# A change to a kernel

A Trainium2 kernel in raw Bass. Each change is traced through the code before it is run; then its result is given, and at the end why.

## The inputs

From the reference program:

~~~python
D_MODEL = 1024
BATCH = 1
SEQ = 512
DEPTH = 2
N_A_LAYERS = DEPTH // 2
N_B_LAYERS = DEPTH - N_A_LAYERS
PLE_DIM = 256
D_FF = 4 * D_MODEL
NORM_EPS = 1e-6
RWKV_HEAD = 64
RWKV_HEADS = D_MODEL // RWKV_HEAD
DECAY_LORA = max(32, int(round(D_MODEL ** 0.5 * 1.8 / 32)) * 32)
AAA_LORA = max(32, int(round(D_MODEL ** 0.5 * 1.8 / 32)) * 32)
GATE_LORA = max(32, int(round(0.6 * D_MODEL ** 0.8 / 32)) * 32)
GN_EPS = 64e-5
DIFF_HEAD = 64
DIFF_HEADS = D_MODEL // (2 * DIFF_HEAD)
DIFF_QK = DIFF_HEADS * 2 * DIFF_HEAD
DIFF_V = DIFF_HEADS * 2 * DIFF_HEAD
Q_BLOCK = 128
N_BUCKETS = 32
MAX_DIST = 128
kernel_name = "yoco_rwkv7_diffattn_hybrid"
_drawn_inputs = setup_inputs
def setup_inputs(seed: int = 0) -> dict:
    key = jax.random.key(seed)
    ks = iter(jax.random.split(key, 40))
    nrm = lambda shape, s: jax.random.normal(next(ks), shape, jnp.float32) * s
    uni = lambda shape, lo, hi: jax.random.uniform(next(ks), shape, jnp.float32, lo, hi)
    D, NA, NB = D_MODEL, N_A_LAYERS, N_B_LAYERS
    return {
        "x": nrm((BATCH, SEQ, D), 1.0),
        "p": nrm((DEPTH, BATCH, SEQ, PLE_DIM), 1.0),
        "norm_g": 1.0 + nrm((DEPTH, 3, D), 0.05),
        "mlp_w1": nrm((DEPTH, D, D_FF), D ** -0.5),
        "mlp_w2": nrm((DEPTH, D_FF, D), D_FF ** -0.5),
        "ple_w_up": nrm((DEPTH, PLE_DIM, D), PLE_DIM ** -0.5),
        "ple_w_gate": nrm((DEPTH, D, D), D ** -0.5),
        "rwkv_mix": uni((NA, 6, D), 0.0, 1.0),
        "rwkv_w_rkvo": nrm((NA, 4, D, D), D ** -0.5),
        "rwkv_w0": uni((NA, D), -4.0, 1.0),
        "rwkv_w1": nrm((NA, D, DECAY_LORA), D ** -0.5),
        "rwkv_w2": nrm((NA, DECAY_LORA, D), 0.5 * DECAY_LORA ** -0.5),
        "rwkv_a0": nrm((NA, D), 0.1),
        "rwkv_a1": nrm((NA, D, AAA_LORA), D ** -0.5),
        "rwkv_a2": nrm((NA, AAA_LORA, D), AAA_LORA ** -0.5),
        "rwkv_g1": nrm((NA, D, GATE_LORA), D ** -0.5),
        "rwkv_g2": nrm((NA, GATE_LORA, D), GATE_LORA ** -0.5),
        "rwkv_k_k": 0.85 + nrm((NA, D), 0.05),
        "rwkv_k_a": 1.0 + nrm((NA, D), 0.05),
        "rwkv_r_k": nrm((NA, RWKV_HEADS, RWKV_HEAD), 0.1),
        "rwkv_ln_w": 1.0 + nrm((NA, D), 0.05),
        "rwkv_ln_b": nrm((NA, D), 0.02),
        "kv_norm_g": 1.0 + nrm((D,), 0.05),
        "w_k_shared": nrm((D, DIFF_QK), D ** -0.5),
        "w_v_shared": nrm((D, DIFF_V), D ** -0.5),
        "k_norm_g": 1.0 + nrm((DIFF_HEAD,), 0.05),
        "diff_w_q": nrm((NB, D, DIFF_QK), D ** -0.5),
        "diff_q_norm_g": 1.0 + nrm((NB, DIFF_HEAD), 0.05),
        "diff_lam": nrm((NB, 4, DIFF_HEAD), 0.1),
        "diff_subln_g": 1.0 + nrm((NB, 2 * DIFF_HEAD), 0.05),
        "diff_w_o": nrm((NB, DIFF_V, D), DIFF_V ** -0.5),
        "rel_bias": nrm((N_BUCKETS, DIFF_HEADS), 0.5),
    }
def setup_inputs(seed=0):
    import zlib
    import numpy as np
    out = dict(_drawn_inputs(seed))
    spreads = {}
    factors = {'rwkv_w1': 2.931,
     'rwkv_w2': 2.918,
     'rwkv_a0': 2.71,
     'rwkv_k_k': 4.864,
     'rwkv_ln_b': 4.792,
     'kv_norm_g': 2.918,
     'k_norm_g': 5.953,
     'diff_q_norm_g': 5.622,
     'diff_lam': 7.351,
     'diff_subln_g': 3.316}
    for name, (base, spread) in spreads.items():
        noise = np.random.default_rng([zlib.crc32(name.encode()), seed]).standard_normal(out[name].shape)
        drawn = base * np.exp(spread * noise) if base else spread * noise
        out[name] = __import__('jax').numpy.asarray(drawn.astype(out[name].dtype))
    for name, factor in factors.items():
        out[name] = (out[name] * factor).astype(out[name].dtype)
    return out
~~~

## The kernel

This version passes the check below. Parts that the changes do not touch are left out, as marked.

~~~python
import math
from contextlib import ExitStack
import numpy as np
import concourse.bass as bass
from concourse import mybir
F32 = mybir.dt.float32
F32R = mybir.dt.float32r
ALU = mybir.AluOpType
ACT = mybir.ActivationFunctionType
AX = mybir.AxisListType
P = 128
D = 1024
S = 512
CT = D // P
TT = S // P
FF = 4 * D
PLE = 256
HD = 64
CH = 64
QUAD = 4
NQ = CT * S // (CH * QUAD)
BL = 32
HALF = NQ // 2
BUCKETS, MAX_DIST = 32, 128
LAMBDA_INIT = 0.8 - 0.6 * math.exp(-0.3)
KAPPA = math.exp(-0.5)
# ... lines 27 to 29 left out
 V_W0, V_A0, V_KK, V_KA, V_LNW, V_LNB, V_RK) = range(20)
NV = 20
MIX_R, MIX_W, MIX_K, MIX_V, MIX_A, MIX_G = range(6)
# ... lines 33 to 41 left out
C_END = C_SEG + S
# ... lines 43 to 79 left out
class Link:
# ... lines 81 to 86 left out
        self.eng.wait_ge(self.sem, self.n)
# ... lines 88 to 100 stand in the diff
          rwkv_w2, rwkv_a0, rwkv_a1, rwkv_a2, rwkv_g1, rwkv_g2, rwkv_k_k, rwkv_k_a, rwkv_r_k, rwkv_ln_w,
          rwkv_ln_b, kv_norm_g, w_k_shared, w_v_shared, k_norm_g, diff_w_q, diff_q_norm_g, diff_lam,
          diff_subln_g, diff_w_o, rel_bias, consts, out):
    bias_rows = nc.dram_tensor("bias_rows", [8, 640], F32, kind="Internal").ap()
    ctx = ExitStack()
    with ctx:
# ... lines 107 to 109 left out
        def at(name, offset, shape, dtype=F32):
            size = int(np.prod(shape[1:])) * 4
            assert offset + size <= slab_bytes, (name, offset, size)
            return nc.alloc_sbuf_tensor_at(name, shape, dtype, offset=base + offset)
        W_RAW, W_HI, W_LO, XH, XL, XX = 0, 16384, 32768, 49152, 65536, 81920
        ST, HIDH, HIDL, RSTD, TMP, CST = 98816, 180736, 186880, 193024, 195072, 203264
        wraw = at("wraw", W_RAW, [P, 2, 2048])
        whi = at("whi", W_HI, [P, 2, 2048], F32R)
        wlo = at("wlo", W_LO, [P, 2, 2048], F32R)
        xh = at("xh", XH, [P, CT, S], F32R)
        xl = at("xl", XL, [P, CT, S], F32R)
# ... lines 121 to 130 stand in the diff
        cst = at("cst", CST, [P, C_END])
        PV = at("PV", CST + 4 * C_END, [P, CT, NV])
        small = at("small", CST + 4 * C_END + 4 * CT * NV, [P, 224])
        x_ss, x_rms = small[:, 4:8], small[:, 112:116]
        hv = small[:, 0:4]
        omka = small[:, 12:20]
# ... lines 137 to 140 left out
        lamw = small[:, 108:112]
        subg = small[:, 160:161]
        qk_gain = small[:, 161:162]
        one_col = small[:, 184:217]
        St = at("St", ST, [P, 5, CT, S])
        LW, R_, K_, A_, V_ = range(5)
# ... lines 147 to 153 left out
        prep_a = at("prep_a", HIDH, [P, S])
        prep_b = at("prep_b", HIDL, [P, S])
# ... lines 156 to 181 left out
        KT = at("KT", ST, [P, CT, S])
# ... lines 183 to 196 left out
        pb = [ctx.enter_context(nc.psum_tensor(f"pb{i}", [P, S], F32)) for i in range(8)]
# ... lines 198 to 203 left out
        dg_a = cst[:, None, C_DGA:C_DGA + BL].to_broadcast([P, NB, BL])
# ... lines 205 to 211 stand in the diff
            x_unit kv_mm kv_ev bt_mm bt_ev lo_ev vz0 vz1 vb0 vb1 ks_mm ll_ev x5_mm xb_ev t5_mm tt_ev
# ... lines 213 to 224 left out
        def vec(c, v):
            return PV[:, c, v:v + 1]
        def block_rows(w, m2):
            return w.rearrange("(k p) n -> p k n", p=P)[:, :, bass.ds(m2 * 256, 256)]
# ... lines 229 to 251 left out
            return tmp[:, 2 + i % 2, :] if i < 14 else q_last[i - 14][:, :]
# ... lines 253 to 259 stand in the diff
                sp.dma_start(xtok[:, t, :], x[0, t * P:(t + 1) * P, :]).then_inc(s.x_in[t], 16)
            raw = (s.raw0, s.raw1)
            def slot_free(n):
                sp.wait_ge(s.w_lo, n - 1)
            def load(n, par, parts):
                for dst, src in parts:
                    sp.dma_start(dst, src).then_inc(raw[par], 16)
            r0 = wraw[:, 0, :]
            r1 = wraw[:, 1, :]
            def cols(r, w, k=CT):
                return r[:, 0:k * w].rearrange("p (k n) -> p k n", n=w)
            w1v = rwkv_w1[0].rearrange("(k p) n -> p k n", p=P)
# ... lines 272 to 281 stand in the diff
                        sp.wait_ge(s.w_lo, n0 + 2 * i + h - 1)
                        v = block_rows(w, 2 * i + h)
                        for q in range(2):
                            sp.dma_start(cols(wraw[:, (n0 + h) % 2, :], 256)[:, 4 * q:4 * q + 4, :],
                                         v[:, 4 * q:4 * q + 4, :]).then_inc(raw[(n0 + h) % 2], 16)
            def mlp(layer, n0):
                for half in range(2):
# ... lines 289 to 297 left out
                    with sp.Fori(0, 4) as i:
                        for h in range(2):
                            sp.wait_ge(s.w_lo, m0 + 2 * i + h - 1)
                            rows = mlp_w2[layer][half * 2048 + h * 1024:half * 2048 + (h + 1) * 1024, :]
                            v = block_rows(rows, i)
                            for q in range(2):
                                sp.dma_start(cols(wraw[:, (m0 + h) % 2, :], 256)[:, 4 * q:4 * q + 4, :],
                                             v[:, 4 * q:4 * q + 4, :]).then_inc(raw[(m0 + h) % 2], 16)
                    if half == 0:
                        sp.wait_ge(s.hid_rdy, 32 * layer + 16)
                        sp.dma_start(ptok[:, :, :], p[layer, 0].rearrange("(t p) d -> p t d", p=P)).then_inc(s.p_in, 16)
            def up(layer, n):
                slot_free(n)
# ... lines 311 to 317 stand in the diff
            sp.dma_start(gn_c[:, :], consts[:, C_CEN:C_HOT]).then_inc(s.gnc_in, 16)
            for k in range(2):
                sp.wait_ge(s.y_mm[k], HALF)
            for t in range(TT):
                sp.dma_start(xtok2[:, t, :], x[0, t * P:(t + 1) * P, :]).then_inc(s.x2_in, 16)
# ... lines 323 to 350 left out
        def _(pool):
# ... lines 352 to 360 left out
            def low(n, par, rng, first):
                pool.wait_ge(s.w_hi, n + 1)
                if not first:
                    pool.wait_ge(s.pe_step, 8 * (n - 1))
                if rng.stop == 2048:
                    front = slice(0, 1024)
                    pool.tensor_tensor(wlo[:, par, front], wraw[:, par, front], whi[:, par, front].bitcast(F32),
                                       ALU.subtract)
# ... lines 369 to 389 stand in the diff
            def even_blocks(q):
# ... lines 391 to 438 left out
        def _(pe):
            mm = pe.matmul
            def three(o, n, w, xs, first, last):
                (wh, wl), (ah, al) = w, xs
                mm(o, wh, ah, start=first, stop=False)
                mm(o, wh, al, start=False, stop=False)
                return mm(o, wl, ah, start=False, stop=last)
            def wslice(par, c0):
                return whi[:, par, c0:c0 + P], wlo[:, par, c0:c0 + P]
            def xs(k):
                return xh[:, k, :], xl[:, k, :]
            pe.wait_ge(s.cst_in, 16)
            def input_turn(c, t):
                return mm(pb[c][:, t * P:(t + 1) * P], xtok[:, t, c * P:(c + 1) * P], rstd[:, t * P:(t + 1) * P],
# ... lines 453 to 468 stand in the diff
            ins.then_inc(s.x_tr, 1)
# ... lines 470 to 478 left out
            def shared_total_two():
                for m in range(2):
# ... lines 481 to 487 stand in the diff
                        pe.wait_ge(s.x_ready, x_base + k + 1)
# ... lines 489 to 523 stand in the diff
                    j = c % 4
                    mm(pb[4 + c // 4][32 * j:32 * j + 32, :], bones[:, 0:P:4], tmp[:, c % 2, :], start=True, stop=True)\
                        .then_inc(s.kk_ps, 1)
                return f
            def kk_spread(c):
                def f():
                    pe.wait_ge(s.kk_rs, 1 + c // 4)
                    if c >= 3:
                        pe.wait_ge(s.kn, KB_BEFORE[c])
                    r = slice(32 * (c % 4), 32 * (c % 4) + 32)
                    mm(pb[KB_BANK[c]][:, :], ex2[r, :], rstd[r, :], start=True, stop=True).then_inc(s.kb_ps, 1)
                return f
            def b_score(q):
                def f():
                    c0, t = units_of(q)
# ... lines 539 to 559 left out
            def two_scores(q):
                def f():
                    b_score(q)()
                    b_score(q + 1)()
                return f
            def kk_two(c):
                def f():
# ... lines 567 to 588 stand in the diff
# ... lines 589 to 603 left out
            def k_score(q, u):
                c0, t = units_of(q)
# ... lines 606 to 1095 left out
        def _(act):
            A = act.activation
            raw = (s.raw0, s.raw1)
# ... lines 1099 to 1101 left out
            for dst, src in ((vrows[0:6, :], norm_g.rearrange("a b n -> (a b) n")), (vrows[6:7, :], row(kv_norm_g)),
                             (vrows[7:13, :], rwkv_mix[0]), (vrows[13:14, :], rwkv_w0), (vrows[14:15, :], rwkv_a0),
# ... lines 1104 to 1111 stand in the diff
                if free is not None:
                    act.wait_ge(s.pe_step, free + k + 1)
                if gain is None:
                    A(xh[:, k, :], src, ACT.Copy).then_inc(s.x_hi, 1)
                else:
                    A(xh[:, k, :], src, ACT.Copy, scale=gain).then_inc(s.x_hi, 1)
# ... lines 1118 to 1122 left out
            for t in range(TT):
                act.wait_ge(s.x_in[t], 16)
                if t >= 2:
                    act.wait_ge(s.x_sq, t - 1)
                A(tmp[:, 2 * (t % 2):2 * (t % 2) + 2, :].rearrange("p a b -> p (a b)"), xtok[:, t, :], ACT.Square,
                  accum_out=x_ss[:, t:t + 1]).then_inc(s.x_sq, 1)
# ... lines 1129 to 1194 stand in the diff
                    act.wait_ge(s.kb_ps, 4)
                A(rstd[:, :], pb[4 + i][:, :], ACT.Sqrt, bias=eps_0).then_inc(s.kk_rt, 1)
            def decays(c):
                act.wait_ge(s.g_cum, 16)
                act.wait_ge(s.dec, 8)
                if 2 <= c < 6:
                    act.wait_ge(s.prep, c - 1)
                A(inverse_decay(c), St[:, R_, c, :], ACT.Exp, scale=KAPPA).then_inc(s.exps, 1)
                A(gC[:, c * 8:(c + 1) * 8], St[:, R_, c, CH - 1:S:CH], ACT.Exp, scale=-KAPPA).then_inc(s.exps, 1)
                act.wait_ge(s.exps, 3 * c + 2)
                A(St[:, R_, c, :], St[:, R_, c, :], ACT.Exp, scale=-KAPPA).then_inc(s.exps, 1)
            def raw_scores(q):
# ... lines 1207 to 1258 stand in the diff
                return t[:, :, :].rearrange("p u t -> p (u t)")
# ... lines 1260 to 1313 left out
            def square(c):
                if c == 0:
                    for x in range(2):
                        act.wait_ge(s.y_ev[x], NQ)
                    A(small[0:1, 180:181], small[0:1, 84:85], ACT.Sqrt)
                if c >= 4:
                    act.wait_ge(s.gn_ps, 1)
                A(y_square[c % 4], St[:, LW, c, :], ACT.Square).then_inc(s.gn_sq, 1)
# ... lines 1322 to 1361 left out
            def square(c, slot, src_sem, src_count):
                i = squares[0]
                squares[0] += 1
                act.wait_ge(src_sem, src_count)
                if i >= 2 and i not in (PE_SUMS, PE_SUMS + 1):
                    act.wait_ge(s.acc, added(i) if slot == 2 else added(i - 1))
                A(tmp[:, slot, :], X[:, c, 0:S], ACT.Square).then_inc(s.sq_rdy, 1)
# ... lines 1369 to 1544 left out
        def _(dve):
            link = Link(dve, s.vec_link)
            tt, stt, ts = dve.tensor_tensor, dve.scalar_tensor_tensor, dve.tensor_scalar
            dve.memset(eps_n, NORM_EPS).then_inc(s.vec_link, 1)
            dve.memset(eps_g, GN_EPS).then_inc(s.vec_link, 1)
            link.n = 2
# ... lines 1551 to 1582 stand in the diff
                for k in range(ahead):
                    mixed(k)
# ... lines 1585 to 1592 stand in the diff
                if z.stop:
# ... lines 1594 to 1601 stand in the diff
                for m, mix in ((0, MIX_W), (1, MIX_A)):
# ... lines 1603 to 1659 stand in the diff
                dve.reciprocal(rstd[:, :], rstd[:, :]).then_inc(s.kk_rs, 1)
            def prep(c):
                lw, k, a = (St[:, kind, c, :] for kind in (LW, K_, A_))
# ... lines 1663 to 1681 left out
            def r_tiles(b):
                dve.wait_ge(s.pe_step, 8 * (N_R + b + 1))
                for m in range(2):
                    c = 2 * b + m
                    dve.wait_ge(s.exps, 3 * c + 3)
# ... lines 1687 to 1693 stand in the diff
# ... lines 1694 to 1698 left out
# ... lines 1699 to 1705 stand in the diff
                prep(c)
            dve.wait_ge(s.prep, 8)
            dve.wait_ge(s.vec_link, link.n)
# ... lines 1709 to 2081 left out
~~~

## The check

Each version is built for the chip and then run in the instruction-level simulator with its race detector on. The run must end, and the outputs must be finite and agree with the reference within bounds. A version can fail by a data race, a semaphore race, a deadlock, NaN or inf, wrong values, a read of memory that it has not written, or a refusal by the build. The simulator fills memory that was never written with NaN and refuses most reads of bytes that still belong to an earlier tile.

## Change 1, to the kernel above

~~~diff
--- before.py
+++ after.py
@@ -88,13 +88,13 @@
     def __call__(self, ins):
         self.mark(ins)
         self.wait()
-N_W1, N_A1, N_G1, N_WA2, N_K, N_R, N_V, N_G2, N_WO = 0, 1, 2, 3, 4, 8, 12, 16, 17
+N_OLD, N_NEW, N_K0, N_K1, N_G1, N_WA2, N_K2, N_K3, N_R, N_V, N_G2, N_WO = 0, 1, 2, 3, 4, 5, 6, 7, 8, 12, 16, 17
 L_MLP = (21, 74)
 N_KS, N_VS, N_Q, N_DO = 58, 62, 66, 70
 N_ALL = 111
-X_W, X_A, X_G, X_K, X_R, X_V, X_Y, X_M0, X_P0, X_KV, X_Q, X_O, X_M1, X_P1 = (8 * i for i in range(14))
+X_H, X_K, X_G, X_R, X_V, X_Y, X_M0, X_P0, X_KV, X_Q, X_O, X_M1, X_P1 = (8 * i for i in range(13))
 PE_SUMS = 22
-DX_POOL = 5
+H_ACT, H_DVE = (0, 1, 3, 5, 7), (2, 4, 6)
 def added(i):
     return i if i <= PE_SUMS else max(PE_SUMS, i - 2)
 def trunk(nc, x, p, norm_g, mlp_w1, mlp_w2, ple_w_up, ple_w_gate, rwkv_mix, rwkv_w_rkvo, rwkv_w0, rwkv_w1,
@@ -121,10 +121,13 @@
         X = at("X", XX, [P, CT, S + 4])
         lora_h = at("lora_h", HIDH, [P, 3, S], F32R)
         lora_l = at("lora_l", HIDL, [P, 3, S], F32R)
-        rate_h = at("rate_h", ST + 2 * 16384 + 4 * 2048, [P, S], F32R)
-        rate_l = at("rate_l", ST + 2 * 16384 + 5 * 2048, [P, S], F32R)
-        wa_raw = at("wa_raw", ST + 16384 + 6 * 2048, [P, 1024])
-        wa_h = at("wa_h", ST + 2 * 16384 + 2 * 2048, [P, 1024], F32R)
+        lora_f = at("lora_f", HIDL, [P, 3, S])
+        hh = at("hh", ST, [P, CT, S + 4], F32R)
+        hl = at("hl", ST + 16512, [P, CT, S + 4], F32R)
+        rate_h = at("rate_h", ST + 3 * 16384 + 6 * 2048, [P, S], F32R)
+        rate_l = at("rate_l", ST + 3 * 16384 + 7 * 2048, [P, S], F32R)
+        wa_raw = at("wa_raw", ST + 3 * 16384 + 4 * 2048, [P, 1024])
+        wa_h = at("wa_h", ST + 2 * 16384 + 4 * 2048, [P, 1024], F32R)
         wa_l = at("wa_l", ST + 2 * 16384 + 6 * 2048, [P, 1024], F32R)
         rstd = at("rstd", RSTD, [P, S])
         tmp = at("tmp", TMP, [P, 4, S])
@@ -205,7 +208,7 @@
         dg_b = cst[:, None, C_DGB:C_DGB + BL].to_broadcast([P, NB, BL])
         tri_r = cst[:, None, C_TRS + CH:C_TRS + 2 * CH].to_broadcast([P, QUAD, CH])
         names = """gnc_in raw0 raw1 w_hi w_lo pe_step cst_in cst2_in x_in0 x_in1 x_in2 x_in3 rows_in hrows_in x2_in p_in lam_in hot_in
-            rel_in bvec_out strip_in out_st x_tr x_sq x_rt x_rs x_dg dx par_tr par_ev small_set gains lam_s lam_e
+            rel_in bvec_out strip_in out_st x_tr x_sq x_rt x_rs x_dg dx par_tr par_ev small_set edge_set w_sub gains lam_s lam_e
             h_ready h_act wa_in x_edge mix_b x_hi x_ready dx_v acc norm_ps norm_rt dense_a dense_v act_link vec_link pool_link
             w_mix lora_hi lora_rdy g_cum dec exps kk_sq kk_ps kk_rt kk_rs kb_ps kn prep
             bs_mm nl_raw nl_mask inv_ld inv_lk inv_d tdg
@@ -253,7 +256,9 @@
         def inverse_decay(c):
             return (prep_a, prep_b)[c % 2][:, :] if c < 6 else St[:, V_, c, :]
         def mix_place(i, k):
-            return k % 4 if i != 4 else 2 + k % 2
+            return 2 + k % 2 if i == 3 else k % 4
+        def h_made(k):
+            return (s.h_act, H_ACT.index(k) + 1) if k in H_ACT else (s.h_ready, H_DVE.index(k) + 1)
         @block.sync
         def _(sp):
             for t in range(TT):
@@ -272,10 +277,23 @@
             a1v = rwkv_a1[0].rearrange("(k p) n -> p k n", p=P)
             g1v = rwkv_g1[0].rearrange("(k p) n -> p k n", p=P)
             load(0, 0, [(cols(r0, P)[:, :, 0:64], w1v), (cols(r0, P)[:, :, 64:128], a1v)])
-            load(2, 1, [(cols(r1, 256)[:, :, 0:128], g1v[:, :, 0:128]),
-                        (cols(r1, 256)[:, :, 128:256], g1v[:, :, 32:160])])
+            def quarter(w, m2, par):
+                for q in range(2):
+                    sp.dma_start(cols(wraw[:, par, :], 256)[:, 4 * q:4 * q + 4, :],
+                                 block_rows(w, m2)[:, 4 * q:4 * q + 4, :]).then_inc(raw[par], 16)
+            key_w = rwkv_w_rkvo[0, 1]
+            quarter(key_w, 0, 1)
             sp.dma_start(wa_raw[0:64, :], rwkv_w2[0]).then_inc(s.wa_in, 16)
             sp.dma_start(wa_raw[64:128, :], rwkv_a2[0]).then_inc(s.wa_in, 16)
+            sp.wait_ge(s.w_lo, N_NEW + 1)
+            quarter(key_w, 1, 0)
+            sp.wait_ge(s.w_lo, N_K0 + 1)
+            load(N_G1, 1, [(cols(r1, 256)[:, :, 0:128], g1v[:, :, 0:128]),
+                           (cols(r1, 256)[:, :, 128:256], g1v[:, :, 32:160])])
+            sp.wait_ge(s.w_lo, N_K1 + 1)
+            quarter(key_w, 2, 0)
+            sp.wait_ge(s.w_lo, N_G1 + 1)
+            quarter(key_w, 3, 1)
             def square(w, n0):
                 with sp.Fori(0, 2) as i:
                     for h in range(2):
@@ -311,7 +329,6 @@
                 v = ple_w_up[layer].rearrange("(k p) n -> p k n", p=P)
                 dst = cols(wraw[:, n % 2, :], 1024, 2)
                 load(n, n % 2, [(dst[:, k:k + 1, :], v[:, k:k + 1, :]) for k in range(2)])
-            square(rwkv_w_rkvo[0, 1], N_K)
             square(rwkv_w_rkvo[0, 0], N_R)
             square(rwkv_w_rkvo[0, 2], N_V)
             sp.wait_ge(s.bt_mm, HALF // 2)
@@ -369,21 +386,23 @@
                     rng = slice(1024, 2048)
                 pool.tensor_tensor(wlo[:, par, rng], wraw[:, par, rng], whi[:, par, rng].bitcast(F32),
                                    ALU.subtract).then_inc(s.w_lo, 1)
-            low(0, 0, slice(0, 1024), True)
-            for k in range(DX_POOL):
-                pool.wait_ge(s.h_act if k % 2 else s.h_ready, k // 2 + 1)
-                if k == 0:
-                    pool.wait_ge(s.x_edge, 1)
+            pool.wait_ge(s.w_mix, 2)
+            pool.tensor_tensor(wraw[:, 0, 0:1024], wraw[:, 0, 0:1024], wraw[:, 0, 1024:2048], ALU.subtract).then_inc(s.w_sub, 1)
+            pool.wait_ge(s.x_edge, 1)
+            for k in range(CT):
+                pool.wait_ge(*h_made(k))
                 pool.tensor_tensor(St[:, V_, k, :], X[:, k, 3:3 + S], X[:, k, 4:4 + S], ALU.subtract).then_inc(s.dx, 1)
             def lows(n0, n1):
                 assert (n1 - n0) % 2 == 0
                 with pool.Fori(0, (n1 - n0) // 2) as i:
                     for h in range(2):
                         low(n0 + 2 * i + h, (n0 + h) % 2, slice(0, 2048), False)
-            pool.wait_ge(s.w_lo, N_K + 1)
-            pool.wait_ge(s.pe_step, 24)
-            low(N_K + 1, 1, slice(0, 2048), True)
-            lows(N_K + 2, N_V + 4)
+            pool.wait_ge(s.w_lo, N_WA2 + 1)
+            pool.wait_ge(s.pe_step, 8 * (N_K1 + 1))
+            low(N_K2, 0, slice(0, 2048), True)
+            pool.wait_ge(s.pe_step, 8 * (N_G1 + 1))
+            low(N_K3, 1, slice(0, 2048), True)
+            lows(N_R, N_V + 4)
             link = Link(pool, s.pool_link)
             pool.wait_ge(s.pe_step, 8 * N_G2)
             pool.tensor_copy(Xc[:, :, BL:CH], cst[:, None, C_QUAR:C_QUAR + BL].to_broadcast([P, QUAD, BL])).then_inc(s.x_unit, 1)
@@ -453,16 +472,16 @@
                           start=True, stop=True)
             for t in range(TT):
                 pe.wait_ge(s.x_dg, t + 1)
-                if t == 2:
+                for c in range(CT - 1):
+                    ins = input_turn(c, t)
+                    if t == TT - 1:
+                        ins.then_inc(s.x_tr, 1)
+                if t == TT - 2:
                     pe.wait_ge(s.rows_in, 160)
                     for k in range(CT):
                         pe.transpose(pb[7][:, k * NV:(k + 1) * NV], vrows[:, k * P:(k + 1) * P], ident[0:NV, 0:NV])
                     pe.wait_ge(s.hrows_in, 80)
                     pe.transpose(pb[7][:, CT * NV:CT * NV + 3], hrows[:, :], ident[0:3, 0:3]).then_inc(s.par_tr, 1)
-                for c in range(CT - 1):
-                    ins = input_turn(c, t)
-                    if t == TT - 1:
-                        ins.then_inc(s.x_tr, 1)
             pe.wait_ge(s.par_ev, 2)
             for t in range(TT):
                 ins = input_turn(CT - 1, t)
@@ -481,7 +500,7 @@
                     pe.wait_ge(s.sq_rdy, PE_SUMS + m + 1)
                     ins = mm(pb[4][:, :], ones, tmp[:, m, :], start=False, stop=m == 1)
                 ins.then_inc(s.norm_ps, 1)
-            def dense_block(n, par, pair, width=2, x_base=None, hook=None, rows=None):
+            def dense_block(n, par, pair, width=2, x_base=None, hook=None, src=xs):
                 pe.wait_ge(s.w_lo, n + 1)
                 for k in range(CT):
                     if x_base is not None:
@@ -489,35 +508,27 @@
                     if hook and k in hook:
                         hook[k]()
                     for m in range(width):
-                        ins = three(pb[2 * pair + m][:, :], n, wslice(par, k * P * width + m * P), xs(k),
+                        ins = three(pb[2 * pair + m][:, :], n, wslice(par, k * P * width + m * P), src(k),
                                     k == 0, k == CT - 1)
                     ins.then_inc(s.pe_step, 1)
-            pe.wait_ge(s.h_ready, 2)
-            pe.wait_ge(s.x_ready, 3)
-            for n, x_base in ((N_W1, X_W), (N_A1, X_A)):
+            def h_and_prev(c0):
+                return lambda k: (hh[:, k, c0:c0 + S], hl[:, k, c0:c0 + S])
+            pe.wait_ge(*h_made(0))
+            for n, c0 in ((N_OLD, 3), (N_NEW, 4)):
                 pe.wait_ge(s.w_lo, n + 1)
                 for k in range(CT):
-                    pe.wait_ge(s.x_ready, x_base + k + 1)
-                    three(pb[2][:, :], n, wslice(0, 1024 * n + k * P), xs(k), n == N_W1 and k == 0, n == N_A1 and k == CT - 1)\
-                        .then_inc(s.pe_step, 1)
-            pe.wait_ge(s.h_act, 1)
-            dense_block(2, 1, 0, 2, X_G)
-            pe.wait_ge(s.w_lo, 4)
-            pe.wait_ge(s.lora_rdy, 4)
-            for g in range(8):
-                if g == 0:
-                    pe.wait_ge(s.dense_a, 2)
-                elif g == 1:
-                    pe.wait_ge(s.dense_a, 4)
-                else:
-                    pe.wait_ge(s.dense_a, 4 + 2 * (g - 1))
-                pair = 1 - g % 2
-                low_rank = (lora_h[:, 0, :], lora_l[:, 0, :]) if g < 4 else (rate_h[:, :], rate_l[:, :])
-                for m in range(2):
-                    c = (2 * g + m) % 8
-                    w = (wa_h[:, c * P:(c + 1) * P], wa_l[:, c * P:(c + 1) * P])
-                    ins = three(pb[2 * pair + m][:, :], 3, w, low_rank, True, True)
-                ins.then_inc(s.pe_step, 1)
+                    pe.wait_ge(s.x_ready, X_H + k + 1)
+                    three(pb[0][:, :], n, wslice(0, 1024 * (1 - n) + k * P), h_and_prev(c0)(k), n == N_OLD and k == 0,
+                          n == N_NEW and k == CT - 1).then_inc(s.pe_step, 1)
+            for k in (4, 5):
+                pe.wait_ge(*h_made(k))
+            dense_block(N_K0, 1, 2, 2, X_K)
+            for k in (2, 3):
+                pe.wait_ge(*h_made(k))
+            dense_block(N_K1, 0, 1)
+            pe.wait_ge(s.dense_a, 2)
+            pe.wait_ge(*h_made(1))
+            dense_block(N_G1, 1, 0, 2, X_G, None, h_and_prev(4))
             def kk_total(c):
                 def f():
                     pe.wait_ge(s.kk_sq, c + 1)
@@ -567,22 +578,35 @@
                     kk_spread(c)()
                     kk_spread(c + 1)()
                 return f
-            hooks = {1: {3: kk_total(0), 4: kk_total(1)}, 2: {3: kk_total(2), 4: kk_total(3)},
-                     3: {3: kk_total(4), 4: kk_total(5)}, 4: {4: kk_total(6), 5: kk_total(7), 6: kk_spread(0), 7: kk_two(1)},
-                     5: {5: kk_spread(3)}, 8: {7: kk_spread(4)},
-                     9: {1: two_scores(0), 2: kk_spread(5), 3: two_scores(2), 4: kk_spread(6), 5: two_scores(4),
-                         6: kk_spread(7), 7: two_scores(6)}, 11: {5: two_scores(8)}}
-            for t in range(12):
+            pe.wait_ge(s.w_lo, N_WA2 + 1)
+            pe.wait_ge(s.lora_rdy, 4)
+            for g in range(8):
+                pe.wait_ge(s.dense_a, 6 + 2 * g)
+                if g in (4, 5):
+                    kk_total(g - 4)()
+                pair = 1 - g % 2
+                low_rank = (lora_h[:, 0, :], lora_l[:, 0, :]) if g < 4 else (rate_h[:, :], rate_l[:, :])
+                for m in range(2):
+                    c = (2 * g + m) % 8
+                    w = (wa_h[:, c * P:(c + 1) * P], wa_l[:, c * P:(c + 1) * P])
+                    ins = three(pb[2 * pair + m][:, :], N_WA2, w, low_rank, True, True)
+                ins.then_inc(s.pe_step, 1)
+            pe.wait_ge(s.dense_a, 22)
+            dense_block(N_K2, 0, 1, 2, None, {5: kk_total(2), 6: kk_total(3)})
+            pe.wait_ge(s.dense_a, 24)
+            dense_block(N_K3, 1, 0)
+            hooks = {0: {2: kk_total(4), 3: kk_total(5), 6: kk_total(6), 7: kk_total(7)},
+                     1: {1: kk_spread(0), 2: kk_two(1), 6: kk_spread(3)}, 4: {7: kk_spread(4)},
+                     5: {1: two_scores(0), 2: kk_spread(5), 3: two_scores(2), 5: two_scores(4), 6: kk_spread(6), 7: two_scores(6)},
+                     6: {2: kk_spread(7)}, 7: {5: two_scores(8)}}
+            for t in range(8):
                 if t < 2:
-                    pe.wait_ge(s.dense_a, 18 + 2 * t)
+                    pe.wait_ge(s.dense_a, 26 + 2 * t)
                 elif t < 6:
-                    pe.wait_ge(s.dense_a, 20 + 2 * (t - 1))
-                elif t < 10:
-                    pe.wait_ge(s.dense_v, 2 * (t - 5))
+                    pe.wait_ge(s.dense_v, 2 * (t - 1))
                 else:
-                    pe.wait_ge(s.dense_a, 28 + 2 * (t - 9))
-                dense_block(N_K + t, t % 2, 1 - t % 2, 2, {0: X_K, 4: X_R, 8: X_V}.get(t),
-                            hooks.get(t))
+                    pe.wait_ge(s.dense_a, 28 + 2 * (t - 5))
+                dense_block(N_R + t, t % 2, 1 - t % 2, 2, {0: X_R, 4: X_V}.get(t), hooks.get(t))
             pe.wait_ge(s.prep, CT)
             pe.wait_ge(s.dense_v, 8)
             def unit(h):
@@ -1104,8 +1128,8 @@
                              (vrows[15:16, :], rwkv_k_k), (vrows[16:17, :], rwkv_k_a), (vrows[17:18, :], rwkv_ln_w),
                              (vrows[18:19, :], rwkv_ln_b), (vrows[19:20, :], rwkv_r_k.rearrange("o h n -> o (h n)"))):
                 act.dma_start(dst, src).then_inc(s.rows_in, 16)
-            def high(n, par, steps=None):
-                act.wait_ge(raw[par], 16 * (n - par))
+            def high(n, par, steps=None, loads=None):
+                act.wait_ge(raw[par], 16 * (n - par) if loads is None else loads)
                 act.wait_ge(s.pe_step, 8 * (n - 1) if steps is None else steps)
                 A(whi[:, par, :], wraw[:, par, :], ACT.Copy).then_inc(s.w_hi, 1)
             def split_high(k, src, gain, free):
@@ -1129,66 +1153,90 @@
                 act.wait_ge(s.x_sq, t + 1)
                 A(x_rms[:, t:t + 1], x_ss[:, t:t + 1], ACT.Sqrt, bias=eps_n, scale=1.0 / D).then_inc(s.x_rt, 1)
             act.wait_ge(s.par_ev, 1)
-            for c in range(CT):
+            def h_high(c):
                 act.wait_ge(s.x_tr, c + 1)
-                A(xh[:, c, :], pb[c][:, :], ACT.Copy, scale=vec(c, V_N00)).then_inc(s.x_hi, 1)
-                if c % 2:
-                    A(X[:, c, 4:4 + S], pb[c][:, :], ACT.Copy, scale=vec(c, V_N00)).then_inc(s.h_act, 1)
-                if c == 1:
-                    act.wait_ge(s.raw0, 32)
-                    A(whi[:, 0, 0:1024], wraw[:, 0, 0:1024], ACT.Copy).then_inc(s.w_hi, 1)
+                A(hh[:, c, 4:4 + S], pb[c][:, :], ACT.Copy, scale=vec(c, V_N00)).then_inc(s.x_hi, 1)
+            def h_copy(c):
+                act.wait_ge(s.x_ready, X_H + c + 1)
+                A(X[:, c, 4:4 + S], pb[c][:, :], ACT.Copy, scale=vec(c, V_N00)).then_inc(s.h_act, 1)
+            h_high(0)
+            h_high(1)
             act.wait_ge(s.w_mix, 2)
             A(whi[:, 0, 1024:2048], wraw[:, 0, 1024:2048], ACT.Copy).then_inc(s.w_hi, 1)
-            for k in range(CT):
-                act.wait_ge(s.dx, k + 1 if k < DX_POOL else DX_POOL)
-                if k >= DX_POOL:
-                    act.wait_ge(s.dx_v, k - DX_POOL + 1)
-                split_high(k, St[:, V_, k, :], None, 0)
-                if k == 3:
-                    act.wait_ge(s.raw1, 32)
-                    A(whi[:, 1, :], wraw[:, 1, :], ACT.Copy).then_inc(s.w_hi, 1)
-            act.wait_ge(s.wa_in, 32)
-            A(wa_h[:, :], wa_raw[:, :], ACT.Copy).then_inc(s.w_hi, 1)
-            def mix_high(i, k, free):
-                act.wait_ge(s.mix_b, 8 * (i - 2) + k + 1)
-                split_high(k, tmp[:, mix_place(i, k), :], None, free)
+            h_copy(0)
+            for c in range(2, CT):
+                h_high(c)
+            act.wait_ge(s.w_sub, 1)
+            A(whi[:, 0, 0:1024], wraw[:, 0, 0:1024], ACT.Copy).then_inc(s.w_hi, 1)
+            h_copy(1)
+            h_copy(3)
+            high(N_K0, 1, 0, 32)
+            h_copy(5)
+            h_copy(7)
+            def mix_high(i, k, free, dst=xh[:, :, :]):
+                act.wait_ge(s.mix_b, 8 * (i - 1) + k + 1)
+                if free is not None:
+                    act.wait_ge(s.pe_step, free + k + 1)
+                A(dst[:, k, :], tmp[:, mix_place(i, k), :], ACT.Copy).then_inc(s.x_hi, 1)
             def mixes(i, free):
                 for k in range(CT):
                     mix_high(i, k, free)
-            mixes(2, 8 * 1)
+            def key_taken(b, n):
+                act.wait_ge(s.pe_step, 8 * (n + 1))
+                for m in range(2):
+                    A(St[:, K_, 2 * b + m, :], pb[(4, 2, 2, 0)[b] + m][:, :], ACT.Copy).then_inc(s.dense_a, 1)
+            def kk_square(c):
+                if c >= 2:
+                    act.wait_ge(s.kk_ps, c - 1)
+                else:
+                    act.wait_ge(s.x_ready, X_G + CT)
+                act.wait_ge(s.dense_a, (2, 2, 2, 2, 20, 20, 20, 20)[c] + c + 1)
+                A(tmp[:, c % 2, :], St[:, K_, c, :], ACT.Square, scale=vec(c, V_KK)).then_inc(s.kk_sq, 1)
+            for k in range(CT):
+                mix_high(1, k, None)
+                if k == 4:
+                    high(N_K1, 0, 16, 64)
             act.wait_ge(s.pe_step, 16)
-            A(rstd[0:64, :], pb[2][0:64, :], ACT.Tanh).then_inc(s.dense_a, 1)
-            A(rstd[64:128, :], pb[2][64:128, :], ACT.Copy).then_inc(s.dense_a, 1)
-            act.wait_ge(s.dense_a, 2)
-            for dst, r, z in ((lora_h[:, 0, :], slice(0, 64), slice(64, 128)), (rate_h[:, :], slice(64, 128), slice(0, 64))):
-                A(dst[r], rstd[r, :], ACT.Copy).then_inc(s.lora_hi, 1)
-                A(dst[z], rstd[z, :], ACT.Copy, scale=0.0).then_inc(s.lora_hi, 1)
-            act.wait_ge(s.pe_step, 24)
+            A(rstd[0:64, :], pb[0][0:64, :], ACT.Tanh).then_inc(s.dense_a, 1)
+            A(rstd[64:128, :], pb[0][64:128, :], ACT.Copy).then_inc(s.dense_a, 1)
+            for k in range(CT):
+                if k == 2:
+                    high(N_G1, 1, 24, 64)
+                if k == 5:
+                    act.wait_ge(s.dense_a, 2)
+                    for dst, r, z in ((lora_h[:, 0, :], slice(0, 64), slice(64, 128)), (rate_h[:, :], slice(64, 128), slice(0, 64))):
+                        A(dst[r], rstd[r, :], ACT.Copy).then_inc(s.lora_hi, 1)
+                        A(dst[z], rstd[z, :], ACT.Copy, scale=0.0).then_inc(s.lora_hi, 1)
+                mix_high(2, k, None, hh[:, :, 4:4 + S])
+            key_taken(0, N_K0)
+            kk_square(0)
+            kk_square(1)
+            act.wait_ge(s.wa_in, 32)
+            A(wa_h[:, :], wa_raw[:, :], ACT.Copy).then_inc(s.w_hi, 1)
+            key_taken(1, N_K1)
+            high(N_K2, 0, 32)
+            A(small[0:1, 180:181], small[0:1, 84:85], ACT.Sigmoid)
+            act.wait_ge(s.pe_step, 8 * (N_G1 + 1))
             for m in range(2):
-                A(St[:, K_, m, :], pb[m][:, :], ACT.Sigmoid).then_inc(s.dense_a, 1)
-            act.wait_ge(s.dense_a, 3)
-            A(lora_h[:, 1, :], St[:, K_, 0, :], ACT.Copy).then_inc(s.lora_hi, 1)
-            act.wait_ge(s.dense_a, 4)
-            A(lora_h[0:96, 2, :], St[0:96, K_, 1, :], ACT.Copy, scale=0.0).then_inc(s.lora_hi, 1)
-            A(lora_h[96:128, 2, :], St[96:128, K_, 1, :], ACT.Copy).then_inc(s.lora_hi, 1)
-            high(4, 0, 16)
+                A(lora_f[:, 1 + m, :], pb[m][:, :], ACT.Sigmoid).then_inc(s.dense_a, 1)
             for g in range(8):
-                act.wait_ge(s.pe_step, 24 + g + 1)
+                act.wait_ge(s.pe_step, 8 * N_WA2 + g + 1)
                 for m in range(2):
                     c = (2 * g + m) % 8
                     kind, bias = (LW, V_W0) if g < 4 else (A_, V_A0)
                     A(St[:, kind, c, :], pb[2 * (1 - g % 2) + m][:, :], ACT.Sigmoid, bias=vec(c, bias))\
                         .then_inc(s.dense_a, 1)
-                mix_high(3, g, 8 * 2)
-            high(5, 1, 24)
+            high(N_K3, 1, 40)
+            act.wait_ge(s.dense_a, 8)
+            act.wait_ge(s.lam_s, 1)
+            A(lora_h[:, 1, :], lora_f[:, 1, :], ACT.Copy).then_inc(s.lora_hi, 1)
+            A(lora_h[0:96, 2, :], lora_f[0:96, 2, :], ACT.Copy, scale=0.0).then_inc(s.lora_hi, 1)
+            A(lora_h[96:128, 2, :], lora_f[96:128, 2, :], ACT.Copy).then_inc(s.lora_hi, 1)
+            kk_square(2)
+            kk_square(3)
             def decay_before(c):
                 act.wait_ge(s.g_cum, 2 * c + 2)
-                A(St[:, LW, c, :], (prep_a, prep_b)[c % 2][:, :], ACT.Exp, scale=-KAPPA).then_inc(s.dec, 1)
-            def kk_square(c):
-                if c >= 2:
-                    act.wait_ge(s.kk_ps, c - 1)
-                act.wait_ge(s.dense_a, 20 + c + 1)
-                A(tmp[:, c % 2, :], St[:, K_, c, :], ACT.Square, scale=vec(c, V_KK)).then_inc(s.kk_sq, 1)
+                A(St[:, LW, c, :], St[:, LW, c, :], ACT.Exp, scale=-KAPPA).then_inc(s.dec, 1)
             def kk_root(i):
                 act.wait_ge(s.kk_ps, 4 * i + 4)
                 if i:
@@ -1207,52 +1255,53 @@
                 act.wait_ge(s.bs_mm, q + 1)
                 A(NL[q // HALF][:, QUAD * (q % HALF):QUAD * (q % HALF + 1), :].rearrange("p u t -> p (u t)"),
                   pb[score_bank(q)][:, :], ACT.Copy).then_inc(s.nl_raw, 1)
-            for t in range(12):
-                n = N_K + t
-                if t == 9:
+            A(lamw[:, 2:4], lamw[:, 0:2], ACT.Exp).then_inc(s.lam_e, 1)
+            for c in range(CT):
+                decay_before(c)
+            key_taken(2, N_K2)
+            for k in range(CT):
+                mix_high(3, k, 8 * N_K3)
+                if k == 1:
+                    high(N_R, 0)
+                elif k == 4:
+                    kk_square(4)
+                    kk_square(5)
+                elif k == 5:
+                    key_taken(3, N_K3)
+                elif k == 6:
+                    high(N_R + 1, 1)
+            kk_square(6)
+            kk_square(7)
+            kk_root(0)
+            decays(0)
+            decays(1)
+            for t in range(8):
+                n = N_R + t
+                if t == 5:
                     act.wait_ge(s.prep, QUAD)
                     act.wait_ge(s.dense_v, QUAD)
                     act.wait_ge(s.x_ready, X_V + CT)
-                if t == 9:
                     for m in range(HALF):
                         raw_scores(m)
                 if t == 3:
-                    kk_root(0)
-                    mixes(4, 8 * (N_K + 3))
-                if t == 7:
-                    mixes(5, 8 * (N_R + 3))
-                if t < 4 or t >= 8:
-                    kind, c = (K_, 2 * t) if t < 4 else (V_, 2 * (t - 8))
-                    if t == 11:
+                    mixes(4, 8 * (N_R + 3))
+                if t >= 4:
+                    c = 2 * (t - 4)
+                    if t == 7:
                         act.wait_ge(s.prep, CT)
                     act.wait_ge(s.pe_step, 8 * (n + 1))
                     for m in range(2):
-                        A(St[:, kind, c + m, :], pb[2 * (1 - t % 2) + m][:, :], ACT.Copy).then_inc(s.dense_a, 1)
-                if t < 4:
-                    kk_square(2 * t)
-                    kk_square(2 * t + 1)
+                        A(St[:, V_, c + m, :], pb[2 * (1 - t % 2) + m][:, :], ACT.Copy).then_inc(s.dense_a, 1)
                 if n + 2 < N_G2:
                     high(n + 2, t % 2)
-                if t < 4:
-                    if t == 0:
-                        act.wait_ge(s.lam_s, 1)
-                        A(lamw[:, 2:4], lamw[:, 0:2], ACT.Exp).then_inc(s.lam_e, 1)
-                        for c in range(5):
-                            decay_before(c)
-                    if t == 1:
-                        for c in range(5, CT):
-                            decay_before(c)
-                    if t == 3:
-                        decays(0)
-                        decays(1)
-                elif t == 4:
+                if t == 0:
                     decays(2)
                     decays(3)
-                elif t == 5:
+                elif t == 1:
                     kk_root(1)
                     decays(4)
                     decays(5)
-                elif t == 7:
+                elif t == 3:
                     decays(6)
                     decays(7)
             def flat(t):
@@ -1551,32 +1600,33 @@
             dve.wait_ge(s.vec_link, 2)
             dve.memset(eps_0, 0.0).then_inc(s.small_set, 1)
             dve.memset(X[:, :, 0:4], 0.0).then_inc(s.x_edge, 1)
+            for t in (hh, hl):
+                dve.memset(t[:, :, 0:4].bitcast(F32), 0.0).then_inc(s.edge_set, 1)
             link(dve.memset(one_col, 0.0))
             link(dve.memset(one_col[:, 1:2], 1.0))
             dve.wait_ge(s.cst_in, 16)
             for t in range(TT):
-                if t == 3:
-                    dve.wait_ge(s.par_tr, 1)
-                    dve.tensor_copy(PV[:, :, :], pb[7][:, 0:CT * NV].rearrange("p (c v) -> p c v", v=NV)).then_inc(s.par_ev, 1)
-                    dve.tensor_copy(hv[:, 0:3], pb[7][:, CT * NV:CT * NV + 3]).then_inc(s.par_ev, 1)
                 dve.wait_ge(s.x_rt, t + 1)
                 dve.reciprocal(x_rms[:, t:t + 1], x_rms[:, t:t + 1]).then_inc(s.x_rs, 1)
                 dve.wait_ge(s.x_rs, t + 1)
                 ts(rstd[:, t * P:(t + 1) * P], ident, x_rms[:, t:t + 1], None, ALU.mult).then_inc(s.x_dg, 1)
+            dve.wait_ge(s.par_tr, 1)
+            dve.tensor_copy(PV[:, :, :], pb[7][:, 0:CT * NV].rearrange("p (c v) -> p c v", v=NV)).then_inc(s.par_ev, 1)
+            dve.tensor_copy(hv[:, 0:3], pb[7][:, CT * NV:CT * NV + 3]).then_inc(s.par_ev, 1)
             dve.wait_ge(s.par_ev, 2)
-            link(ts(omka, PV[:, :, V_KA], -1.0, 1.0, ALU.mult, ALU.add))
-            link(ts(qk_gain, hv[:, 1:2], HD ** -0.5, hv[:, 0:1], ALU.mult, ALU.mult))
-            link(ts(subg, hv[:, 2:3], 1.0 - LAMBDA_INIT, None, ALU.mult))
             def norm_finish(i):
                 dve.wait_ge(s.norm_rt, i)
                 link(dve.reciprocal(rstd[:, :], rstd[:, :]))
             def low(k, src, n):
                 dve.wait_ge(s.x_hi, n + 1)
                 tt(xl[:, k, :], src, xh[:, k, :].bitcast(F32), ALU.subtract).then_inc(s.x_ready, 1)
-            def mixes(i, mix):
-                ahead = 2 if i != 4 else 1
+            def mixes(i, mix, dst=(xh[:, :, :], xl[:, :, :]), weights=None):
+                ahead = 1 if i == 3 else 2
+                high, rest = dst
                 def mixed(k):
-                    if k >= 2 * ahead or i > 2:
+                    if i == 1:
+                        dve.wait_ge(s.dx, k + 1)
+                    if k >= 2 * ahead or i > 1:
                         dve.wait_ge(s.x_ready, 8 * i + max(k - 2 * ahead, -1) + 1)
                     stt(tmp[:, mix_place(i, k), :], St[:, V_, k, :], vec(k, V_MIX + mix), X[:, k, 4:4 + S], ALU.mult, ALU.add)\
                         .then_inc(s.mix_b, 1)
@@ -1585,8 +1635,11 @@
                 for k in range(CT):
                     if k + ahead < CT:
                         mixed(k + ahead)
-                    dve.wait_ge(s.mix_b, 8 * (i - 2) + k + 1)
-                    low(k, tmp[:, mix_place(i, k), :], 8 * i + k)
+                    dve.wait_ge(s.mix_b, 8 * (i - 1) + k + 1)
+                    dve.wait_ge(s.x_hi, 8 * i + k + 1)
+                    tt(rest[:, k, :], tmp[:, mix_place(i, k), :], high[:, k, :].bitcast(F32), ALU.subtract).then_inc(s.x_ready, 1)
+                    if k == 3 and weights:
+                        weights()
             def lora_low(dst, high, src, r):
                 z = slice(64, 128) if r == slice(0, 64) else slice(0, r.start)
                 tt(dst[r], src[r], high[r].bitcast(F32), ALU.subtract).then_inc(s.lora_rdy, 1)
@@ -1594,8 +1647,8 @@
                     ts(dst[z], src[z], 0.0, None, ALU.mult).then_inc(s.lora_rdy, 1)
             def weight_low(n, dst, src, high):
                 dve.wait_ge(s.w_hi, n + 1)
-                if n == 1:
-                    dve.wait_ge(s.w_lo, 1)
+                if n in (N_K1, N_G1):
+                    dve.wait_ge(s.pe_step, 16 if n == N_K1 else 24)
                 tt(dst, src, high.bitcast(F32), ALU.subtract).then_inc(s.w_lo, 1)
             def weight_mixes():
                 dve.wait_ge(s.raw0, 32)
@@ -1603,57 +1656,41 @@
                     w, mixed = (wraw[:, 0, 1024 * j:1024 * j + 1024].rearrange("p (k c) -> p k c", c=P)[:, :, 64 * m:64 * m + 64]
                                 for j in range(2))
                     tt(mixed, w, PV[:, :, V_MIX + mix:V_MIX + mix + 1].to_broadcast([P, CT, 64]), ALU.mult).then_inc(s.w_mix, 1)
+            weight_mixes()
+            dve.wait_ge(s.edge_set, 2)
             for k in range(CT):
-                if k % 2:
-                    dve.wait_ge(s.h_act, k // 2 + 1)
-                else:
-                    dve.wait_ge(s.x_hi, k + 1)
+                dve.wait_ge(s.x_hi, k + 1)
+                stt(hl[:, k, 4:4 + S], pb[k][:, :], vec(k, V_N00), hh[:, k, 4:4 + S].bitcast(F32), ALU.mult, ALU.subtract)\
+                    .then_inc(s.x_ready, 1)
+                if k in H_DVE:
                     ts(X[:, k, 4:4 + S], pb[k][:, :], vec(k, V_N00), None, ALU.mult).then_inc(s.h_ready, 1)
-                stt(xl[:, k, :], pb[k][:, :], vec(k, V_N00), xh[:, k, :].bitcast(F32), ALU.mult, ALU.subtract).then_inc(s.x_ready, 1)
-                if k == 3:
-                    weight_mixes()
-            for k in range(DX_POOL, CT):
-                if k % 2:
-                    dve.wait_ge(s.h_act, k // 2 + 1)
-                else:
-                    dve.wait_ge(s.h_ready, k // 2 + 1)
-                tt(St[:, V_, k, :], X[:, k, 3:3 + S], X[:, k, 4:4 + S], ALU.subtract).then_inc(s.dx_v, 1)
-            weight_low(1, wlo[:, 0, 1024:2048], wraw[:, 0, 1024:2048], whi[:, 0, 1024:2048])
-            for k in range(CT):
-                if k < DX_POOL:
-                    dve.wait_ge(s.dx, k + 1)
-                else:
-                    dve.wait_ge(s.dx_v, k - DX_POOL + 1)
-                low(k, St[:, V_, k, :], CT + k)
-                if k == 4:
-                    weight_low(2, wlo[:, 1, :], wraw[:, 1, :], whi[:, 1, :])
-            weight_low(3, wa_l[:, :], wa_raw[:, :], wa_h[:, :])
+                if k == 1:
+                    weight_low(N_OLD, wlo[:, 0, 1024:2048], wraw[:, 0, 1024:2048], whi[:, 0, 1024:2048])
+                if k == CT - 1:
+                    weight_low(N_NEW, wlo[:, 0, 0:1024], wraw[:, 0, 0:1024], whi[:, 0, 0:1024])
+            weight_low(N_K0, wlo[:, 1, :], wraw[:, 1, :], whi[:, 1, :])
+            mixes(1, MIX_K)
+            weight_low(N_K1, wlo[:, 0, :], wraw[:, 0, :], whi[:, 0, :])
+            link(ts(omka, PV[:, :, V_KA], -1.0, 1.0, ALU.mult, ALU.add))
+            link(ts(qk_gain, hv[:, 1:2], HD ** -0.5, hv[:, 0:1], ALU.mult, ALU.mult))
+            link(ts(subg, hv[:, 2:3], 1.0 - LAMBDA_INIT, None, ALU.mult))
+            mixes(2, MIX_G, (hh[:, :, 4:4 + S], hl[:, :, 4:4 + S]),
+                  lambda: weight_low(N_G1, wlo[:, 1, :], wraw[:, 1, :], whi[:, 1, :]))
+            dve.wait_ge(s.lora_hi, 4)
+            lora_low(lora_l[:, 0, :], lora_h[:, 0, :], rstd[:, :], slice(0, 64))
+            lora_low(rate_l[:, :], rate_h[:, :], rstd[:, :], slice(64, 128))
+            weight_low(N_WA2, wa_l[:, :], wa_raw[:, :], wa_h[:, :])
             dve.wait_ge(s.lam_in, 16)
             link(tt(lrow[:, 0:2, :], lrow[:, 0:4:2, :], lrow[:, 1:4:2, :], ALU.mult))
             dve.tensor_reduce(lamw[:, 0:2], lrow[:, 0:2, :], AX.X, ALU.add).then_inc(s.lam_s, 1)
-            mixes(2, MIX_G)
-            dve.wait_ge(s.lora_hi, 4)
-            lora_low(lora_l[:, 0, :], lora_h[:, 0, :], rstd[:, :], slice(0, 64))
-            lora_low(rate_l[:, :], rate_h[:, :], rstd[:, :], slice(64, 128))
-            dve.wait_ge(s.lora_hi, 5)
-            lora_low(lora_l[:, 1, :], lora_h[:, 1, :], St[:, K_, 0, :], slice(0, 128))
-            dve.wait_ge(s.lora_hi, 7)
-            lora_low(lora_l[:, 2, :], lora_h[:, 2, :], St[:, K_, 1, :], slice(96, 128))
-            dve.wait_ge(s.pe_step, 16)
-            weight_low(4, wlo[:, 0, :], wraw[:, 0, :], whi[:, 0, :])
-            mixes(3, MIX_K)
             def log_decays(c):
                 if c == 0:
                     dve.wait_ge(s.cst2_in, 16)
-                    dve.wait_ge(s.lora_rdy, 7)
-                    dve.wait_ge(s.pe_step, 8 * N_K)
-                dve.wait_ge(s.dense_a, 4 + c + 1)
+                dve.wait_ge(s.dense_a, 8 + c + 1)
                 dve.tensor_tensor_scan(St[:, R_, c, :], cst[:, C_SEG:C_SEG + S], St[:, LW, c, :], 0.0, ALU.mult, ALU.add)\
                     .then_inc(s.g_cum, 1)
                 dve.wait_ge(s.g_cum, 2 * c + 1)
-                if c >= 2:
-                    dve.wait_ge(s.dec, c - 1)
-                tt((prep_a, prep_b)[c % 2][:, :], St[:, R_, c, :], St[:, LW, c, :], ALU.subtract).then_inc(s.g_cum, 1)
+                tt(St[:, LW, c, :], St[:, R_, c, :], St[:, LW, c, :], ALU.subtract).then_inc(s.g_cum, 1)
             def kk_invert(i):
                 dve.wait_ge(s.kk_rt, i + 1)
                 link(ts(rstd[:, :], rstd[:, :], 1e-12, None, ALU.max))
@@ -1687,7 +1724,11 @@
                     tt(St[:, R_, c, :], St[:, R_, c, :], pb[2 * (1 - b % 2) + m][:, :], ALU.mult).then_inc(s.dense_v, 1)
             for c in range(CT):
                 log_decays(c)
-            mixes(4, MIX_R)
+            dve.wait_ge(s.lora_hi, 5)
+            lora_low(lora_l[:, 1, :], lora_h[:, 1, :], lora_f[:, 1, :], slice(0, 128))
+            dve.wait_ge(s.lora_hi, 7)
+            lora_low(lora_l[:, 2, :], lora_h[:, 2, :], lora_f[:, 2, :], slice(96, 128))
+            mixes(3, MIX_R)
             dve.wait_ge(s.lam_e, 1)
             link(tt(lamf, lamw[:, 2:3], lamw[:, 3:4], ALU.subtract))
             link(ts(lamf, lamf, LAMBDA_INIT, None, ALU.add))
@@ -1699,7 +1740,7 @@
             r_tiles(1)
             prep(3)
             r_tiles(2)
-            mixes(5, MIX_V)
+            mixes(4, MIX_V)
             kk_invert(1)
             r_tiles(3)
             for c in range(QUAD, CT):
~~~

### Trace

1. Hunks in order.
- Constants: new block order N_OLD 0, N_NEW 1, N_K0 2, N_K1 3, N_G1 4, N_WA2 5, N_K2 6, N_K3 7. X_H 0, X_K 8, X_G 16, X_R 24, X_V 32. H_ACT and H_DVE replace DX_POOL.
- Buffers: lora_f on HIDL; hh and hl, `[P, CT, S + 4]` each, on ST; rate_*, wa_raw and wa_h moved.
- Names: edge_set and w_sub added. mix_place is renumbered and h_made is new.
- sp: key quarters and g1 loads reordered, with w_lo waits.
- pool: w_sub subtraction of weights, all eight dx, then lows from N_K2.
- pe: the w1/a1 product becomes OLD on shifted h plus NEW on h in pb[0]. K0 uses pb[4..5], K1 pb[2..3], G1 pb[0..1] from hh/hl. Then the eight low-rank groups, K2, K3, and R/V in a loop of 8.
- act: h_high/h_copy, mixes, key_taken, kk_square, decay_before in place.
- dve: edge memsets, hl, mixes with dst, the low parts, log_decays in place.

2. Weight algebra. OLD multiplies `wslice(0, 1024 * (1 - n) + k * P)`, with n=0 giving columns 1024 on, the mixed weights, by c0=3, the previous token. NEW multiplies w minus mixed by c0=4. The sum is w·h + mixed·(h_prev − h), the intended value. Pool's subtraction waits `s.w_mix, 2`, and ACT's copy of that half waits `s.w_sub, 1`. This closes.

3. Do the first w_hi counts agree? ACT posts OLD (1), NEW (2), K0 (3), K1 (4), G1 (5), then wa_h (6). weight_low(n) waits n+1 in the same order. DVE at k=1 needs w_hi 1. ACT posts it after h_high(1) and w_mix 2, and weight_mixes runs before the DVE loop. No cycle.

4. Slot loads. Raw0 reaches 32 from the first pair and 64 after key quarter 1, which waits w_lo 2. Raw1 reaches 32 with quarter 0 and 64 with g1, which waits w_lo 3. `high(N_K1, 0, 16, 64)` and `high(N_G1, 1, 24, 64)` match these. pe_step 24 needs x_ready up to 16, which mixes(1) supplies before DVE reaches the G1 low part. The K2 load gives raw0 96 against 16*(6−0)=96, and K3 gives raw1 96 against 16*(7−1)=96. Counts hold.

5. PSUM banks at the start. OLD writes pb[0] after h_made(0), i.e. h_act 1, itself behind x_ready 1, so both readers of pb[0] are finished. K0 waits for h_made(4) and h_made(5), K1 for 2 and 3, G1 for 1 and dense_a 2, which covers the Tanh and Copy of pb[0]. Each bank's old reader is named by a wait.

6. Byte map of ST. One kind of St is 8*512*4 = 16384 bytes, so LW is 0–16384, R_ 16384–32768, K_ 32768–49152, A_ 49152–65536. hh is 8*516*4 = 16512 bytes, 0–16512. `hl = at("hl", ST + 16512, ...)` runs 16512–33024. So hl ends 256 bytes inside K_. Row hl[:, 7, :] starts at 16512 + 7*2064 = 30960; byte 32768 is its column 452, so hl[:, 7, 452:516] is the same memory as St[:, K_, 0, 0:64].

7. Is hl[:, 7] dead when K_ channel block 0 is written? Its h use ends with NEW, pe_step 16. But hl has a second life: `mixes(2, MIX_G, (hh[:, :, 4:4 + S], hl[:, :, 4:4 + S]), ...)` has DVE write hl[:, 7, 4:516], posting x_ready 24. Then `dense_block(N_G1, 1, 0, 2, X_G, None, h_and_prev(4))` has PE read it at k=7, moving pe_step to 40.

8. The writer of K_ block 0 is ACT: `key_taken(0, N_K0)`, whose only wait is pe_step 8*(2+1) = 24, the end of K0. G1 is two blocks later. In ACT's order key_taken(0) comes right after mix_high(2, 7). That instruction posts x_hi 24, which is what DVE waits on before `tt(rest[:, 7, :], ...)`. So after x_hi 24, ACT writes St[:, K_, 0, :] with no wait on x_ready, while DVE writes hl[:, 7, 4:516].

9. Does another wait order them? kk_square(0) waits `s.x_ready, X_G + CT`, but it stands after key_taken(0). The mix_b wait before mix_high(2, 7) covers only DVE's stt into tmp, before the hl write. No raw or wa_in wait lies between. On the PE side, G1 waits dense_a 2, reached by Tanh and Copy; key_taken(0) makes 3 and 4, which G1 does not await. G1's k=7 wait on x_ready 24 is met by DVE alone. So neither ACT against DVE (write/write) nor ACT against PE (write/read of the low part) is ordered.

10. Can values survive by luck? No order of the two writes keeps both: if DVE lands last, key columns 0–63 of block 0 hold gate residues; if ACT lands last before PE reads, G1 multiplies the key as a low part. The overlap is real on every schedule, but it is a race before it is a wrong number.

11. The other overlays, briefly. rate_h/rate_l sit in A_[6], A_[7], read by groups 4–7. A_ blocks 6 and 7 are written at g=7 after pe_step 48, when group 7 has read the rates. wa_raw sits in A_[4..5], written at g=6 after DVE's weight_low(N_WA2). wa_h and wa_l occupy K_[4..7], written by key_taken(2) after K2, which follows all groups. LW is written from g=0 after G1 has finished with hh. These hold.

12. lora_f shares bytes with lora_l rows 1 and 2. DVE's subtraction is elementwise in place, and waits on lora_hi 5 and 7 cover the ACT reads. The memset edges are guarded by `dve.wait_ge(s.edge_set, 2)` and x_ready for PE.

13. Weighing: waits and counts traced raise no hang, and the 256-byte overlap of hl[:, 7] with K_[0] has accesses from ACT, DVE and PE that nothing orders. The race detector should report this before the outputs are compared; wrong values would be the second consequence. The forecast is a data race.

Verdict before the run: it fails with a data race (chance of passing: 4 in 100).

### Result

The version failed with a data race.

~~~text
RaceCondition: Single-core race (core 0)
WRITE(hl_59) without proper synchronization with prior op WRITE(St_70) which is Activation instruction #61, but this WRITE is only synchronized with Activation instructions through #60.
Prior Instruction I-8656 : ACT Activation wait:S[pe_step]>=24 out=[dt.float32@St_70_set+8192:[[20480, 128], [1, 512]]] in=[dt.float32@pb4_set:[[512, 128], [1, 512]], 0, 1, 0] func=ActivationFunctionType.Copy  update:S[dense_a]++1
Current Instruction I-10809 : DVE TensorTensor wait:S[x_hi]>=24 out=[dt.float32r@hl_59_set+3616:[[4128, 128], [1, 512]]] in=[dt.float32@tmp_66_set+1536:[[2048, 128], [1, 512]], dt.float32@hh_58_set+3616:[[4128, 128], [1, 512]]] op=AluOpType.subtract  update:S[x_ready]++1
~~~

## Trying a fix

Step 8 found this fault. "Prior" I-8656 is the ACT copy from `pb4` under `pe_step` 24; "Current" I-10809 is DVE's write of `hl[:, 7]` under `x_hi` 24. A wait for `pe_step` 40 before `key_taken(0, N_K0)` orders the write after both DVE and step 9's PE read.

~~~diff
--- before.py
+++ after.py
@@ -1209,4 +1209,5 @@
                         A(dst[z], rstd[z, :], ACT.Copy, scale=0.0).then_inc(s.lora_hi, 1)
                 mix_high(2, k, None, hh[:, :, 4:4 + S])
+            act.wait_ge(s.pe_step, 8 * (N_G1 + 1))
             key_taken(0, N_K0)
             kk_square(0)
~~~

PE reaches 40 only after `x_ready` 24 and its last read of `hl[:, 7]`, so both conflicts close. G1 needs `dense_a` 2 and the high parts, all posted before the new wait, so no cycle appears. The order of `dense_a` and `w_hi` increments is unchanged, and `pb[4]` and `pb[5]` are not reused before `dense_a` 14. The remaining risk is a later fault, in the reordered hooks or banks chosen in left-out lines, that this race hid. Chance of passing: 77 in 100.

The patched version passed the check.

The pass confirms that holding `key_taken(0, N_K0)` until `pe_step` 40 cures the race; the patched version was not run on a chip. The wait keeps the shared bytes and gives up overlap with G1: block 1, the two `kk_square` calls, the `wa_h` copy and `key_taken(1, N_K1)` now also follow G1, though only block 0 shares bytes. The placement of `hl` is another place to mend.

## Why change 1 failed

The rule comes from the message and the code: accesses by different engines to shared bytes need an order when at least one writes. Before the change the parts of h and of the gate mix lay in `xh` and `xl`, outside `St`, so no key write could meet them. The Trainium skill's architecture page calls unsynchronised concurrent access a real hazard, so a chip is open to corrupted keys or gate inputs too.

The trace in hindsight. The forecast was right. Step 6, with the overlap of 256 bytes, and steps 8 and 9, with the missing order, decided it.

Step 10 is false in "No order of the two writes keeps both": if DVE writes, PE reads `hl[:, 7]`, and ACT writes afterwards, both survive. That is the order which the patched version enforces.

Step 11 is false in "wa_h and wa_l occupy K_[4..7], written by key_taken(2)": that call writes blocks 4 and 5, and `key_taken(3, N_K3)` writes 6 and 7, which hold `wa_l`, after K3.

The message settles the DVE and ACT pair. The PE read against ACT's write was not reported by the failing run; it follows from the code, and the same wait orders it.

To carry over. When a change lays a buffer over other blocks, add up its end in bytes, padding included, and for each overlapped block check that its next writer is ordered after the buffer's last use, including a later reuse.
